# A change to a kernel

A Trainium2 kernel in raw Bass. Each change is traced through the code before it is run; then its result is given, and at the end why.

## The inputs

From the reference program:

~~~python
D_MODEL = 1024
BATCH = 1
SEQ = 512
DEPTH = 1
N_DIFF_HEADS = 4
DIFF_QK_DIM = 64
DIFF_V_DIM = 2 * DIFF_QK_DIM
DIFF_WIDTH = N_DIFF_HEADS * DIFF_V_DIM
N_RET_HEADS = 4
RET_QK_DIM = 64
RET_V_DIM = 2 * RET_QK_DIM
RET_WIDTH = N_RET_HEADS * RET_V_DIM
MIX_WIDTH = DIFF_WIDTH + RET_WIDTH
PROJ_SIZES = (
    N_DIFF_HEADS * 2 * DIFF_QK_DIM,
    N_DIFF_HEADS * 2 * DIFF_QK_DIM,
    DIFF_WIDTH,
    N_RET_HEADS * RET_QK_DIM,
    N_RET_HEADS * RET_QK_DIM,
    RET_WIDTH,
    RET_WIDTH,
)
PROJ_WIDTH = sum(PROJ_SIZES)
PROJ_SPLITS = tuple(int(s) for s in np.cumsum(PROJ_SIZES)[:-1])
ROPE_THETA = 10000.0
Q_BLOCK = 128
RET_CHUNK = 128
RMS_EPS = 1e-5
N_EXPERTS = 32
TOP_K = 4
D_FF_EXPERT = D_MODEL
SWIGLU_LIMIT = 7.0
SWIGLU_ALPHA = 1.702
MOE_BLOCK = 128
kernel_name = 'hybrid_diffattn_retention_moe'
_drawn_inputs = setup_inputs
def setup_inputs(seed: int = 0) -> dict:
    key = jax.random.key(seed)
    ks = jax.random.split(key, 20)
    f32 = jnp.float32
    L = DEPTH
    x = jax.random.normal(ks[0], (BATCH, SEQ, D_MODEL), f32)
    positions = jnp.broadcast_to(jnp.arange(SEQ, dtype=jnp.int32), (BATCH, SEQ))
    norm1_g = 1.0 + 0.02 * jax.random.normal(ks[1], (L, D_MODEL), f32)
    w_in = jax.random.normal(ks[2], (L, D_MODEL, PROJ_WIDTH), f32) * D_MODEL ** -0.5
    lambda_q1 = 0.1 * jax.random.normal(ks[3], (L, DIFF_QK_DIM), f32)
    lambda_k1 = 0.1 * jax.random.normal(ks[4], (L, DIFF_QK_DIM), f32)
    lambda_q2 = 0.1 * jax.random.normal(ks[5], (L, DIFF_QK_DIM), f32)
    lambda_k2 = 0.1 * jax.random.normal(ks[6], (L, DIFF_QK_DIM), f32)
    diff_norm_g = 1.0 + 0.02 * jax.random.normal(ks[7], (L, DIFF_V_DIM), f32)
    ret_norm_g = 1.0 + 0.02 * jax.random.normal(ks[8], (L, N_RET_HEADS, RET_V_DIM), f32)
    w_o = jax.random.normal(ks[9], (L, MIX_WIDTH, D_MODEL), f32) * MIX_WIDTH ** -0.5
    norm2_g = 1.0 + 0.02 * jax.random.normal(ks[10], (L, D_MODEL), f32)
    w_router = jax.random.normal(ks[11], (L, D_MODEL, N_EXPERTS), f32) * D_MODEL ** -0.5
    b_router = 0.01 * jax.random.normal(ks[12], (L, N_EXPERTS), f32)
    w_moe_in = jax.random.normal(ks[13], (L, N_EXPERTS, D_MODEL, 2 * D_FF_EXPERT), f32) * D_MODEL ** -0.5
    b_moe_in = 0.01 * jax.random.normal(ks[14], (L, N_EXPERTS, 2 * D_FF_EXPERT), f32)
    w_moe_out = jax.random.normal(ks[15], (L, N_EXPERTS, D_FF_EXPERT, D_MODEL), f32) * D_FF_EXPERT ** -0.5
    b_moe_out = 0.01 * jax.random.normal(ks[16], (L, N_EXPERTS, D_MODEL), f32)
    norm_f_g = 1.0 + 0.02 * jax.random.normal(ks[17], (D_MODEL,), f32)
    return {'x': x, 'positions': positions, 'norm1_g': norm1_g, 'w_in': w_in,
            'lambda_q1': lambda_q1, 'lambda_k1': lambda_k1,
            'lambda_q2': lambda_q2, 'lambda_k2': lambda_k2,
            'diff_norm_g': diff_norm_g, 'ret_norm_g': ret_norm_g, 'w_o': w_o,
            'norm2_g': norm2_g, 'w_router': w_router, 'b_router': b_router,
            'w_moe_in': w_moe_in, 'b_moe_in': b_moe_in,
            'w_moe_out': w_moe_out, 'b_moe_out': b_moe_out, 'norm_f_g': norm_f_g}
def setup_inputs(seed=0):
    import zlib
    import numpy as np
    out = dict(_drawn_inputs(seed))
    spreads = {}
    factors = {'lambda_q2': 8.0, 'b_moe_in': 8.0, 'b_moe_out': 8.0, 'norm_f_g': 2.881}
    for name, (base, spread) in spreads.items():
        noise = np.random.default_rng([zlib.crc32(name.encode()), seed]).standard_normal(out[name].shape)
        drawn = base * np.exp(spread * noise) if base else spread * noise
        out[name] = __import__('jax').numpy.asarray(drawn.astype(out[name].dtype))
    for name, factor in factors.items():
        out[name] = (out[name] * factor).astype(out[name].dtype)
    return out
~~~

## The kernel

This version passes the check below. Parts that the changes do not touch are left out, as marked.

~~~python
from contextlib import ExitStack
import math
import numpy as np
import concourse.bass as bass
from concourse import mybir
F32 = mybir.dt.float32
F32R = mybir.dt.float32r
BF16 = mybir.dt.bfloat16
I32 = mybir.dt.int32
U32 = mybir.dt.uint32
ALU = mybir.AluOpType
ACT = mybir.ActivationFunctionType
AX_X = mybir.AxisListType.X
P = 128
SEQ = 512
D = 1024
NT = SEQ // P
# ... lines 18 to 22 left out
CQ, CK, CV, CRQ, CRK, CRV, CRG = 0, 512, 1024, 1536, 1792, 2048, 2560
NH = 4
# ... lines 25 to 27 left out
NE = 32
TOPK = 4
# ... lines 30 to 40 left out
DOWN, SECOND = 4, 8
RAW = 6
PARTS = 3
SLOTS = P
# ... lines 45 to 55 stand in the diff
TWO_PI_C = 2 * math.pi - TWO_PI_A - TWO_PI_B
# ... lines 57 to 59 left out
C_IDENT, C_DECAY, C_QDEC, C_KDEC, C_FREQ = 0, 128, 640, 896, 900
C_N = 932
def shape_constants():
# ... lines 63 to 68 left out
    for h in range(NH):
        rel = (r[None, :] - r[:, None]).astype(f)
        at = C_DECAY + ((h % 2) * 2 + h // 2) * P
# ... lines 72 to 79 left out
def build(nc, x, positions, norm1_g, w_in, lambda_q1, lambda_k1, lambda_q2, lambda_k2, diff_norm_g,
# ... lines 81 to 83 left out
    with ctx:
        def sb(name, shape, dt=F32):
            return ctx.enter_context(nc.sbuf_tensor(name, shape, dt))
        def sem(name):
            return ctx.enter_context(nc.semaphore(name))
        def sems(name, n):
            return [sem(f"{name}{i}") for i in range(n)]
        def wait(eng, semaphore, value):
            if not (isinstance(value, int) and value <= 0):
                eng.wait_ge(semaphore, value)
        consts_np, masks_np, chunk_decay_np = shape_constants()
        consts_dram = nc.inline_tensor(consts_np, "shape_consts").ap()
# ... lines 96 to 101 stand in the diff
            pass
        split = sb("split", [P, 2 * PARTS, 2 * HALF], F32R)
        resid = sb("resid", [P, NT, D])
        with nc.sbuf_tensor("operands", [P, 20480], F32R) as operands:
            pass
        work = sb("work", [P, 21504])
        cst = sb("cst", [P, C_N])
        cos_sin = sb("cos_sin", [P, 2, NT, 32])
# ... lines 110 to 117 left out
        chunk_decay = sb("chunk_decay", [P, 2])
        b_router_row = sb("b_router_row", [P, NE])
        stat = sb("stat", [P, 56])
        eps_col = sb("eps_col", [P, 1])
        row_max = sb("row_max", [P, 2, 2])
        row_bias = sb("row_bias", [P, 2, 2])
        row_sum = sb("row_sum", [P, 2, 2])
        row_rec = sb("row_rec", [P, 2, 2])
# ... lines 126 to 139 stand in the diff
            return work[0:rows, a:a + n]
        proj = w(0, NT * PROJ).rearrange("p (i c) -> p i c", i=NT)
        junk1 = w(0, NT * D).rearrange("p (i c) -> p i c", i=NT)
        hT_hi, hT_lo = (operands[:, a:a + KT * SEQ].rearrange("p (k t) -> p k t", k=KT) for a in (12288, 16384))
# ... lines 144 to 146 left out
        qkT = w(12288, 12 * SEQ).rearrange("p (g t) -> p g t", g=12)
# ... lines 148 to 162 left out
        qdT = w(20480, 2 * SEQ).rearrange("p (a t) -> p a t", a=2)
# ... lines 164 to 166 left out
        junk2 = w(16896, D)
# ... lines 168 to 176 stand in the diff
        scatters_upto = w(19824, NE, 1).bitcast(I32)
        earlier = w(7680, NE)
        pass_col = w(7712, 4)
        pass_diag = w(7744, IN_TABLE).bitcast(BF16).rearrange("p (a n) -> p a n", a=2)
# ... lines 181 to 184 left out
        picked = w(20160, NT * NE).rearrange("p (i e) -> p i e", i=NT)
        expo = w(20288, NE)
        gates = w(20320, NT * NE).rearrange("p (i e) -> p i e", i=NT)
# ... lines 188 to 198 stand in the diff
        def halves(a):
            return operands[:, a:a + KT * SLOTS].rearrange("p (k t) -> p k t", k=KT)
        xT_hi, xT_lo, actT_hi, actT_lo = (halves(n * KT * SLOTS) for n in range(4))
# ... lines 202 to 204 left out
        y_rows = w(9728, D)
# ... lines 206 to 213 stand in the diff
                  for a in (0, PARTS))
# ... lines 215 to 218 left out
        bank = [pair[i // 2][:, i % 2, :] for i in range(8)]
# ... lines 220 to 244 left out
        pool_passed = sem("pool_passed")
        early_loaded = sem("early_loaded")
        gather_started = sem("gather_started")
# ... lines 248 to 304 left out
        b_in_rounded = sem("b_in_rounded")
        b_in_split = sem("b_in_split")
        table_ready = sem("table_ready")
        diag_ready = sem("diag_ready")
# ... lines 309 to 314 left out
        tokens_named = sem("tokens_named")
        gf_loaded = sem("gf_loaded")
        rows_cleared = sem("rows_cleared")
        raw_full = sems("raw_full", RAW)
# ... lines 319 to 327 stand in the diff
        xT_lo_made = sem("xT_lo_made")
# ... lines 329 to 333 left out
        actT_hi_made = sem("actT_hi_made")
# ... lines 335 to 344 stand in the diff
        last_part_loaded = sems("last_part_loaded", NT)
# ... lines 346 to 349 left out
        class Chain:
            def __init__(self, eng, semaphore):
                self.eng, self.sem, self.before, self.n = eng, semaphore, 0, 0
            def __call__(self, ins):
                ins.then_inc(self.sem, 1)
                self.n += 1
            def settle(self):
                wait(self.eng, self.sem, self.before + self.n)
# ... lines 358 to 362 left out
        def at(row, e):
            return row[0:1, e:e + 1] if isinstance(e, int) else row[0:1, bass.ds(e, 1)]
# ... lines 365 to 371 left out
        class Step:
            def __init__(self, p, j):
                first = isinstance(p, int) and p == 0 and j < DOWN
# ... lines 375 to 378 left out
        def by_pass(eng, body):
            with eng.Fori(0, BLOCKS) as b:
                first = eng.snap(b * IN_BLOCK + 1)
                with eng.If(first < passes[eng]):
                    with eng.Fori(0, IN_BLOCK) as n:
                        p = eng.snap(first + n)
                        with eng.If(p < passes[eng]):
                            body(p)
        passes = {}
        def load_pass_count(eng):
            eng.wait_ge(table_ready, 2)
            passes[eng] = eng.value_load(at(passes_upto, NE - 1), min_val=1, max_val=MAX_PASSES)
        def after_last(eng):
            return eng.value_load(last_pass[0:1, 0:1], min_val=0, max_val=MAX_PASSES - 1) + 1
# ... lines 393 to 395 left out
        def _(sp):
# ... lines 397 to 415 left out
            def expert_of(p):
                return sp.value_load(at(pass_expert, p), min_val=0, max_val=NE - 1)
            def one_pass(p):
                e, before = expert_of(p), expert_of(p - 1)
                for k in range(QUARTERS):
                    load(p, k, up_chunk(e, 0, k))
                for k in range(QUARTERS):
                    load(p, DOWN + k, down_chunk(before, k))
                for k in range(QUARTERS):
                    load(p, SECOND + k, up_chunk(e, 1, k))
# ... lines 426 to 433 left out
            first = expert_of(0)
            sp.wait_ge(early_loaded, 16 * RAW)
            with sp.If(first < 1):
                for n in range(RAW):
                    sp.sem_inc(raw_full[n], 16)
            with sp.Else():
                for n in range(RAW):
                    sp.dma_start(raw[n], first_chunk(first, n)).then_inc(raw_full[n], 16)
            sp.wait_ge(gather_started, 1)
            for k in range(RAW - QUARTERS, QUARTERS):
                load(0, SECOND + k, up_chunk(first, 1, k))
            by_pass(sp, one_pass)
            done = after_last(sp)
# ... lines 447 to 453 stand in the diff
                if r < TOPK - 1:
                    sp.wait_ge(hi_made, all_used + (-4, -2, 0)[r])
                    sp.sem_inc(sp_passed, 1)
                    sp.wait_ge(lo_made, all_used + (-4, -2, 0)[r])
                    sp.sem_inc(sp_passed, 1)
                else:
                    sp.wait_ge(chunk_used, all_used)
                sp.wait_ge(scattered, rows_out[r])
# ... lines 462 to 474 left out
        def _(pe):
# ... lines 476 to 522 left out
            for g in range(12):
                col = (CQ + g * P if g < 8 else CRQ + (g - 8) * P)
# ... lines 525 to 672 left out
            def gate_transpose(i):
                pe.wait_ge(gates_ready, i + 1)
                pe.transpose(bank[2][0:NE, i * P:(i + 1) * P], gates[:, i, :], ident).then_inc(gates_transposed, 1)
# ... lines 676 to 702 left out
            for j in range(NT):
# ... lines 704 to 715 stand in the diff
                for k in range(KH):
# ... lines 717 to 721 left out
            pe.wait_ge(diag_ready, 1)
# ... lines 723 to 729 stand in the diff
            x_transposes(0, 1)
            load_pass_count(pe)
# ... lines 732 to 763 left out
            def first_half(p, before):
                pe.wait_ge(pick_ready, p + 1)
                if before:
# ... lines 767 to 771 left out
                pe.wait_ge(xT_lo_made, p * 2 + 2)
# ... lines 773 to 779 stand in the diff
                    pe.wait_ge(half_read, p * 2)
                bias_of_half(1)
# ... lines 782 to 788 stand in the diff
                x_transposes(p + 1, 1)
                up(p, 1, 3)
            def one_pass(p):
                first_half(p, True)
                pe.wait_ge(down_banks_free, p)
                pe.wait_ge(actT_lo_made, p * 2 - 1)
                down(p, DOWN, 0)
                down(p, DOWN + 1, 1)
                pe.wait_ge(actT_lo_made, p * 2)
                down(p, DOWN + 2, 2)
                down(p, DOWN + 3, 3)
                second_half(p, True)
# ... lines 801 to 803 left out
            done = after_last(pe)
            pe.wait_ge(down_banks_free, done)
# ... lines 806 to 808 left out
            pe.wait_ge(actT_lo_made, done * 2)
# ... lines 810 to 812 left out
        def _(act):
# ... lines 814 to 870 left out
            def head_squares(outputs, i, first_head):
                for h in range(NH):
                    col = 16 + 2 * NH * i + first_head + h
# ... lines 874 to 939 left out
# ... lines 940 to 945 stand in the diff
                act.wait_ge(raw_full[c.slot], c.fill * 16)
                if not (isinstance(c.number, int) and c.number < PARTS):
                    act.wait_ge(chunk_used, c.number + (1 - PARTS))
                act.copy(hi[c.buffer], raw[c.slot]).then_inc(hi_made, 1)
            def x_hi(p, a):
                act.wait_ge(x_transposed, p * 2 + (a + 1))
                if a == 1 and not (isinstance(p, int) and p == 0):
# ... lines 953 to 955 left out
            def sigmoid(p, g):
                last = Step(p, g * SECOND + QUARTERS - 1)
                act.wait_ge(chunk_used, last.number + 1)
                if not (isinstance(p, int) and p == 0 and g == 0):
# ... lines 960 to 963 left out
            def act_hi(p, g):
                act.wait_ge(act_transposed, p * 2 + (g + 1))
                act.copy(actT_hi[:, g * KH:(g + 1) * KH, :], bank[7].rearrange("p (k t) -> p k t", k=KH))\
# ... lines 967 to 973 stand in the diff
                x_hi(p, 0)
                make_hi(p, 0)
                make_hi(p, 1)
                x_hi(p, 1)
                make_hi(p, 2)
                sigmoid(p - 1, 1)
                make_hi(p, 3)
                make_hi(p, 4)
                make_hi(p, 5)
                act_hi(p - 1, 1)
                make_hi(p, 6)
                sigmoid(p, 0)
                for j in range(7, 11):
                    make_hi(p, j)
                scale_rows(p, DOWN + 3)
                act_hi(p, 0)
                make_hi(p, 11)
            load_pass_count(act)
            act.wait_ge(wo_done, NT)
            act.sem_inc(down_banks_free, 1)
# ... lines 994 to 1006 left out
            done = after_last(act)
# ... lines 1008 to 1015 left out
            for i in range(NT):
                act.wait_ge(sum_ready, TOPK * NT - NT + i + 1)
# ... lines 1018 to 1021 left out
        def _(dve):
            chain = Chain(dve, dve_step)
            dve.memset(eps_col[:, :], EPS).then_inc(eps_set, 1)
            def w_in_lo(c):
                dve.wait_ge(w_hi_made, c + 1)
                s = c % PARTS
                dve.tensor_tensor(w_lo[s], ring[:, c % W_RAW], w_hi[s].bitcast(F32), ALU.subtract).then_inc(w_lo_made, 1)
# ... lines 1029 to 1034 left out
            for k in range(KT):
                dve.wait_ge(hT_hi_made, k + 1)
                dve.scalar_tensor_tensor(hT_lo[:, k, :], bank[k], g1_col[:, k:k + 1], hT_hi[:, k, :].bitcast(F32),
                                         ALU.mult, ALU.subtract).then_inc(hT_lo_made, 1)
# ... lines 1039 to 1060 left out
            dve.tensor_scalar(ang[:, 5], ang[:, 4], -1.0, math.pi / 2, ALU.mult, ALU.add).then_inc(ang_ready, 1)
# ... lines 1062 to 1064 left out
            dve.tensor_reduce(lam[:, 0:2], lam_rows[:, 0::2], AX_X, ALU.add).then_inc(lam_dots, 1)
# ... lines 1066 to 1074 left out
            def rotary(c):
# ... lines 1076 to 1085 left out
                dve.tensor_tensor(halves[1], rope_tmp[:, 2], rope_tmp[:, 3], ALU.add).then_inc(rope_done, 1)
# ... lines 1087 to 1110 left out
            def difference(u):
# ... lines 1112 to 1119 left out
                dve.scalar_tensor_tensor(probs[:, b, 0, 0:n], probs[:, b, 0, 0:n], row_rec[:, b, 0:1],
                                         probs[:, b, 1, 0:n], ALU.mult, ALU.add).then_inc(att_ready, 1)
# ... lines 1122 to 1138 left out
            def states():
                dve.wait_ge(ret_kv, 1)
                for j in range(NT - 1):
                    if j:
                        dve.wait_ge(state_ready, 2 * j)
                    for a in range(2):
# ... lines 1145 to 1148 left out
                        else:
                            dve.scalar_tensor_tensor(state[:, j, a, :], state[:, j - 1, a, :], chunk_decay[:, a:a + 1], kv,
                                                     ALU.mult, ALU.add).then_inc(state_ready, 1)
# ... lines 1152 to 1155 left out
            def gate(i):
# ... lines 1157 to 1171 left out
                dve.sem_inc(mix_ready, 1)
# ... lines 1173 to 1190 left out
            def read_places(i):
                dve.wait_ge(place_ready, i + 1)
# ... lines 1193 to 1200 stand in the diff
                dve.tensor_copy(gateT[:, cols], bank[2][0:NE, cols]).then_inc(gateT_ready, 1)
            def add_bias(i):
                for f in range(2):
# ... lines 1204 to 1207 left out
                    dve.tensor_tensor(half, half, bank[(0, 1, 4, 5)[n % 4]], ALU.add).then_inc(bias_out_ready, 1)
# ... lines 1209 to 1211 left out
            att_norm(3)
# ... lines 1213 to 1219 stand in the diff
                    half = resid[:, i, f * 512:(f + 1) * 512]
                    dve.tensor_tensor(half, half, pair[1 + i % 2][:, f, :], ALU.add).then_inc(x2_ready, 1)
# ... lines 1222 to 1230 left out
            for i in range(NT):
                if i < NT - 1:
                    add_to_residual(i)
# ... lines 1234 to 1239 stand in the diff
                    add_to_residual(i + 1)
# ... lines 1241 to 1247 left out
                dve.tensor_tensor(logits, bank[6][:, 0:NE], b_router_row[:, :], ALU.add).then_inc(logits_read, 1)
# ... lines 1249 to 1258 left out
                for k in range(TOPK):
                    if k == 0:
                        chain(dve.tensor_scalar(picked[:, i, :], expert_id, top8_f[:, 0:1], None, ALU.is_equal))
                    else:
                        chain(dve.scalar_tensor_tensor(picked[:, i, :], expert_id, top8_f[:, k:k + 1], picked[:, i, :],
                                                       ALU.is_equal, ALU.add))
                    chain.settle()
                dve.tensor_copy(picked_bf[:, i, :], picked[:, i, :]).then_inc(picked_ready, 1)
                dve.wait_ge(gate_exp, i + 1)
                chain(dve.tensor_tensor(gates[:, i, :], expo, picked[:, i, :], ALU.mult))
# ... lines 1269 to 1287 stand in the diff
            chain(dve.tensor_scalar(n_passes, expert_count, 0.0, None, ALU.is_gt))
            chain.settle()
            for n in range(SLOTS, SEQ, SLOTS):
                chain(dve.scalar_tensor_tensor(n_passes, expert_count, float(n), n_passes, ALU.is_gt, ALU.add))
                chain.settle()
            chain(dve.tensor_tensor_scan(cum_passes, ones_row, n_passes, 0.0, ALU.mult, ALU.add))
# ... lines 1294 to 1300 stand in the diff
            chain(dve.tensor_reduce(pass_col[:, 0:1], earlier, AX_X, ALU.add))
            chain(dve.tensor_tensor(n_passes, earlier, cum_passes, ALU.mult))
            chain.settle()
            chain(dve.tensor_reduce(pass_col[:, 1:2], n_passes, AX_X, ALU.max))
            chain.settle()
# ... lines 1306 to 1333 stand in the diff
                dve.tensor_tensor(lo[c.buffer], raw[c.slot], hi[c.buffer].bitcast(F32), ALU.subtract).then_inc(lo_made, 1)
            def x_lo(p, a):
                dve.wait_ge(xT_hi_made, p * 2 + (a + 1))
                tiles = slice(a * KH, (a + 1) * KH)
                dve.tensor_tensor(xT_lo[:, tiles, :], bank[6 + a].rearrange("p (k t) -> p k t", k=KH),
                                  xT_hi[:, tiles, :].bitcast(F32), ALU.subtract).then_inc(xT_lo_made, 1)
# ... lines 1340 to 1348 left out
            def act_lo(p, g):
                dve.wait_ge(actT_hi_made, p * 2 + (g + 1))
                tiles = slice(g * KH, (g + 1) * KH)
                dve.tensor_tensor(actT_lo[:, tiles, :], bank[7].rearrange("p (k t) -> p k t", k=KH),
                                  actT_hi[:, tiles, :].bitcast(F32), ALU.subtract).then_inc(actT_lo_made, 1)
            def one_pass(p):
                x_lo(p, 0)
                make_lo(p, 0)
# ... lines 1357 to 1367 stand in the diff
                swiglu(p, 0)
                for j in range(7, 11):
                    make_lo(p, j)
                act_lo(p, 0)
                make_lo(p, 11)
# ... lines 1373 to 1382 stand in the diff
            dve.tensor_tensor(b_in_parts[low, :], b_in_rows[low, :], b_in_parts[low, :].bitcast(F32), ALU.subtract)\
                .then_inc(b_in_split, 1)
            load_pass_count(dve)
            make_lo(0, 0)
# ... lines 1387 to 1396 stand in the diff
            make_lo(0, 10)
# ... lines 1398 to 1401 left out
            def counted_pass(p):
                chain.before = start + (p - 1) * STEPS_PER_PASS
                one_pass(p)
                assert chain.n == STEPS_PER_PASS, chain.n
            by_pass(dve, counted_pass)
            done = after_last(dve)
# ... lines 1408 to 1412 left out
            def add_part(r, i):
                dve.wait_ge(parts_loaded[r] if r < TOPK - 1 else last_part_loaded[i], 16)
# ... lines 1415 to 1418 left out
                dve.tensor_tensor(resid[:, i, :], resid[:, i, :], parts[r][:, i, :], ALU.add).then_inc(sum_ready, 1)
# ... lines 1420 to 1427 left out
            dve.wait_ge(rows_sent, 1)
# ... lines 1429 to 1440 left out
        def _(pool):
# ... lines 1442 to 1470 left out
            pool.dma_start(w_router_sb, w_router.rearrange("a (k p) e -> (a p) k e", p=P)).then_inc(late_loaded[1], 16)
# ... lines 1472 to 1489 stand in the diff
                                 cst[n * NE:(n + 1) * NE, C_IDENT + n * NE:C_IDENT + (n + 1) * NE]).then_inc(experts_listed, 1)
# ... lines 1491 to 1580 stand in the diff
def kernel(**inputs):
# ... lines 1582 to 1595 left out
~~~

## The check

Each version is built for the chip and then run in the instruction-level simulator with its race detector on. The run must end, and the outputs must be finite and agree with the reference within bounds. A version can fail by a data race, a semaphore race, a deadlock, NaN or inf, wrong values, a read of memory that it has not written, or a refusal by the build. The simulator fills memory that was never written with NaN and refuses most reads of bytes that still belong to an earlier tile. The race detector takes semaphore waits and drains, with what follows from them, as order. Queue order serves between TensorE's matmuls and transposes, except in the row-tile case below; on another engine it does not order a compute instruction's write after an earlier compute instruction's read, whatever the distance. It also counts as data races, when nothing orders them, two engines on one PSUM bank and 32-partition quadrant, reads included; two matmuls from different row tiles of one tiling mode into one bank and quadrant; and two Pool instructions in which different Q7 cores both read or both write the same 16 partitions, the cores being counted from each operand's start partition. A wait on an engine's compute instruction covers its earlier compute instructions. Most reads of SBUF or PSUM bytes last written under another tensor's name are refused, padding included.

## Change 1, to the kernel above

~~~diff
--- before.py
+++ after.py
@@ -45,11 +45,11 @@
 MAX_PASSES = SEQ * TOPK // SLOTS + NE - 1
 IN_BLOCK = 8
 BLOCKS = (MAX_PASSES - 1 + IN_BLOCK - 1) // IN_BLOCK
-IN_TABLE = BLOCKS * IN_BLOCK + 2
-STEPS_PER_PASS = 4
-STEPS_TO_ROUTE = 5
+IN_TABLE = BLOCKS * IN_BLOCK + 3
+STEPS_PER_PASS = 2
 ACT_LIMIT = LIMIT / (1.0 + math.exp(-SWI_ALPHA * LIMIT))
-NOWHERE = float(2 * TOPK * SEQ)
+NOWHERE = 2 * TOPK * SEQ
+LIST_ROWS = NE * SEQ
 ROPE_CHUNKS = (0, 1, 2, 3, 6, 7)
 TWO_PI_A = 6.28125
 TWO_PI_B = round((2 * math.pi - TWO_PI_A) * 2.0 ** 20) / 2.0 ** 20
@@ -96,6 +96,7 @@
         masks_dram = nc.inline_tensor(masks_np, "shape_masks").ap()
         chunk_decay_dram = nc.inline_tensor(chunk_decay_np, "chunk_decays").ap()
         h2_dram = nc.dram_tensor("h2_rows", [SEQ, D], F32, kind="Internal").ap()
+        lists_dram = nc.dram_tensor("slot_lists", [LIST_ROWS, 4], I32, kind="Internal").ap()
         y_dram = nc.dram_tensor("expert_rows", [SEQ * TOPK, D], F32, kind="Internal").ap()
         ring = sb("ring", [P, RAW, KT, CW])
         with nc.sbuf_tensor("late_ring", [P, RING - RAW, KT, CW], F32) as late_ring:
@@ -126,14 +127,10 @@
         pass_expert = sb("pass_expert", [1, IN_TABLE], I32)
         passes_upto = sb("passes_upto", [1, NE], I32)
         last_pass = sb("last_pass", [1, 1], I32)
-        pos_cur = sb("pos_cur", [P, NT])
-        slot_from = sb("slot_from", [P, NT])
-        first_cur = sb("first_cur", [P, 1])
-        token_next = sb("token_next", [P, 1], I32)
-        list_next = sb("list_next", [P, 2])
-        list_mid = sb("list_mid", [P, 2])
-        dest_cur = sb("dest_cur", [P, 1], I32)
-        gate_cur = sb("gate_cur", [P, 1])
+        pass_list = sb("pass_list", [1, IN_TABLE], I32)
+        token_next = sb("token_next", [P, 2], I32)
+        list_cur = sb("list_cur", [P, 2], I32)
+        dest_cur, gate_cur = list_cur[:, 0:1], list_cur[:, 1:2].bitcast(F32)
         def slot(n):
             return ring[:, n] if n < RAW else late_ring[:, n - RAW]
         def w(a, n, rows=P):
@@ -168,9 +165,16 @@
         h2_row = proj[:, :, 0:D]
         b_out_rows = w(11008, D, NE)
         gateT = w(7168, SEQ, NE)
-        route = w(18944, NT * NE * 4).rearrange("p (i e c) -> p i e c", i=NT, e=NE)
+        entries = w(18944, NT * TOPK * 4).bitcast(I32).rearrange("p (i r c) -> p i r c", i=NT, r=TOPK)
+        entry_at = w(19008, NT * TOPK).bitcast(I32).rearrange("p (i r) -> p i r", i=NT)
+        of_rank = w(19024, TOPK * NE).rearrange("p (r e) -> p r e", r=TOPK)
+        chosen = w(19152, 2 * TOPK * NE).rearrange("p (a r e) -> p a r e", a=2, r=TOPK)
+        chosen_sum = w(19408, 2 * TOPK).rearrange("p (a r) -> p a r", a=2)
+        nth = w(19416, TOPK)
+        expert_base = w(19424, NE)
+        no_entries = w(4864, LIST_ROWS // P * 4).bitcast(I32)
         slot_of = w(19456, NT * NE).rearrange("p (i e) -> p i e", i=NT)
-        pass_first = w(19584, IN_TABLE)
+        pass_step = w(19584, IN_TABLE, 1)
         cum_passes = w(19680, NE)
         n_passes = w(19712, NE)
         expert_count = w(19744, NE)
@@ -188,11 +192,8 @@
         rank = w(20448, NE)
         picked_bf = w(20480, NT * NE // 2).bitcast(BF16).rearrange("p (i e) -> p i e", i=NT)
         ones_row = w(20544, NE)
-        token_id = w(20576, NT)
-        token_row = w(20580, NT)
         expert_id = w(20608, NE)
         rstat = w(20640, 16)
-        slot_id = w(20992, SLOTS)
         pass_number = w(21120, 1)
         expert_rows = w(21128, NE, 2 * NE)
         junk_out = w(8192, D)
@@ -206,8 +207,6 @@
         b_in_parts = operands[:, 4096:4096 + 2 * FF]
         gf_row = w(12288, D)
         x_rows = w(13312, D)
-        onehot = operands[:, 16384:16384 + NT * P].rearrange("p (i s) -> p i s", i=NT)
-        route_cur = operands[:, 16896:16896 + NT * 4].rearrange("p (i c) -> p i c", i=NT)
         pick_bias = operands[:, 6144:6144 + SLOTS]
         raw = [ring[:, s].rearrange("p k c -> p (k c)").rearrange("p (k c) -> p k c", c=HALF) for s in range(RAW)]
         hi, lo = ([split[:, s].rearrange("p (k c) -> p k c", c=HALF) for s in range(a, a + PARTS)]
@@ -319,9 +318,6 @@
         hi_made = sem("hi_made")
         lo_made = sem("lo_made")
         chunk_used = sem("chunk_used")
-        onehot_ready = sem("onehot_ready")
-        list_ready = sem("list_ready")
-        idx_ready = sem("idx_ready")
         gathered = sem("gathered")
         x_transposed = sem("x_transposed")
         xT_hi_made = sem("xT_hi_made")
@@ -335,10 +331,12 @@
         actT_lo_made = sem("actT_lo_made")
         down_banks_free = sem("down_banks_free")
         experts_listed = sem("experts_listed")
-        route_step = sem("route_step")
-        route_ready = sem("route_ready")
-        lists_kept = sem("lists_kept")
         scattered = sem("scattered")
+        entries_cleared = sem("entries_cleared")
+        entries_ready = sem("entries_ready")
+        entries_placed = sem("entries_placed")
+        tokens_loaded = sem("tokens_loaded")
+        list_loaded = sem("list_loaded")
         rows_sent = sem("rows_sent")
         root_warm = sem("root_warm")
         parts_loaded = sems("parts_loaded", TOPK - 1)
@@ -447,7 +445,7 @@
             last = expert_of(done - 1)
             for k in range(QUARTERS):
                 load(done, k, down_chunk(last, k))
-            rows_out = [sp.value_load(at(scatters_upto, NE - TOPK + r), min_val=0, max_val=16 * MAX_PASSES)
+            rows_out = [sp.value_load(at(scatters_upto, NE - TOPK + r), min_val=16, max_val=16 * MAX_PASSES + 16)
                         for r in range(TOPK)]
             all_used = sp.snap(done * CHUNKS)
             for r in range(TOPK):
@@ -704,12 +702,6 @@
                 mm = pe.matmul(bank[7][:, 64:64 + NE], ones_bf[:, :], picked_bf[:, j, :],
                                start=(j == 0), stop=(j == NT - 1))
             mm.then_inc(place_ready, 1)
-            def token_list(p):
-                pe.wait_ge(onehot_ready, p + 1)
-                for i in range(NT):
-                    mm = pe.matmul(bank[6][:, 0:4], onehot[:, i, :], route_cur[:, i, :],
-                                   start=(i == 0), stop=(i == NT - 1))
-                mm.then_inc(list_ready, 1)
             def x_transposes(p, a):
                 if a == 0:
                     pe.wait_ge(gathered, 16 * (p + 1))
@@ -723,7 +715,6 @@
             pe.matmul(bank[7][:, 128:128 + 2 * (IN_TABLE)], ones_bf[:, :],
                       pass_diag.rearrange("p a n -> p (a n)"), start=True, stop=True).then_inc(pass_rows, 1)
             bias_product(2)
-            token_list(0)
             bias_product(3)
             pe.wait_ge(table_ready, 2)
             x_transposes(0, 0)
@@ -773,7 +764,6 @@
                 up(p, 0, 2)
                 if before:
                     act_transposes(p - 1, 1)
-                token_list(p + 1)
                 up(p, 0, 3)
             def second_half(p, before):
                 if before:
@@ -782,7 +772,6 @@
                 up(p, 1, 0)
                 act_transposes(p, 0)
                 up(p, 1, 1)
-                pe.wait_ge(idx_ready, p + 2)
                 x_transposes(p + 1, 0)
                 up(p, 1, 2)
                 pe.wait_ge(actT_lo_made, p * 2 + 1)
@@ -940,6 +929,7 @@
             act.wait_ge(b_in_shifted, 1)
             act.wait_ge(h2_ready, NT)
             act.wait_ge(h2_stored, 16 * NT)
+            act.wait_ge(entries_cleared, 16)
             act.copy(b_in_parts[0:2 * NE, :], b_in_rows).then_inc(b_in_rounded, 1)
             def make_hi(p, j):
                 c = Step(p, j)
@@ -967,7 +957,7 @@
                     .then_inc(actT_hi_made, 1)
             def scale_rows(p, j):
                 act.wait_ge(chunk_used, Step(p, j).number + 1)
-                act.wait_ge(lists_kept, p + 1)
+                act.wait_ge(list_loaded, p * 16)
                 act.activation(y_rows.rearrange("p (f c) -> p f c", f=2), pair[2][:, :, :], ACT.Copy, scale=gate_cur[:, 0:1])\
                     .then_inc(down_banks_free, 1)
             def one_pass(p):
@@ -1193,8 +1183,18 @@
                 dve.scalar_tensor_tensor(slot_of[:, i, :], bank[7][:, 0:NE], 1.0, picked[:, i, :], ALU.add, ALU.mult)\
                     .then_inc(place_read, 1)
                 dve.wait_ge(place_read, i + 1)
-                chain(dve.tensor_scalar(slot_of[:, i, :], slot_of[:, i, :], -1.0, None, ALU.add))
-                chain.settle()
+                chain(dve.tensor_tensor(slot_of[:, i, :], slot_of[:, i, :], expert_base, ALU.add))
+                chain.settle()
+            def place_entries(i):
+                for a, of_expert_at in enumerate((slot_of, gates)):
+                    chain(dve.tensor_tensor(chosen[:, a], of_rank, of_expert_at[:, i, :].unsqueeze(1).to_broadcast([P, TOPK, NE]),
+                                            ALU.mult))
+                chain.settle()
+                chain(dve.tensor_reduce(chosen_sum, chosen, AX_X, ALU.add))
+                chain.settle()
+                dve.tensor_copy(entry_at[:, i, :], chosen_sum[:, 0, :]).then_inc(entries_ready, 1)
+                dve.tensor_copy(entries[:, i, :, 2].bitcast(F32), chosen_sum[:, 1, :]).then_inc(entries_ready, 1)
+                dve.wait_ge(entries_ready, 2 * (i + 1))
             def copy_gates(n):
                 dve.wait_ge(gates_transposed, 2 * n + 2)
                 cols = slice(2 * n * P, 2 * (n + 1) * P)
@@ -1213,7 +1213,7 @@
             mix_evict(1)
             gate(2)
             gate(3)
-            dve.wait_ge(tokens_named, 6)
+            dve.wait_ge(tokens_named, 9)
             def add_to_residual(i):
                 dve.wait_ge(wo_done, i + 1)
                 for f in range(2):
@@ -1234,6 +1234,7 @@
                     h2_norm(i)
                 if i:
                     read_places(i - 1)
+                    place_entries(i - 1)
                 dve.wait_ge(h2_transposed, 2 * i + 2)
                 dve.tensor_copy(mixT[:, i % 2, 4:8, :], bank[7].rearrange("p (k t) -> p k t", k=4)).then_inc(h2T_by_dve, 1)
                 if i == NT - 2:
@@ -1269,19 +1270,16 @@
                 chain(dve.tensor_tensor_scan(rank, ones_row, picked[:, i, :], 0.0, ALU.mult, ALU.add))
                 chain.settle()
                 chain(dve.tensor_reduce(rstat[:, 1:2], gates[:, i, :], AX_X, ALU.add))
-                chain(dve.tensor_tensor(rank, rank, picked[:, i, :], ALU.subtract))
+                chain(dve.tensor_tensor(rank, rank, picked[:, i, :], ALU.mult))
                 chain.settle()
                 chain(dve.reciprocal(rstat[:, 2:3], rstat[:, 1:2]))
-                chain(dve.tensor_scalar(route[:, i, :, 0], rank, token_id[:, i:i + 1], -NOWHERE, ALU.add, ALU.add))
-                chain(dve.tensor_scalar(route[:, i, :, 1], ones_row, token_row[:, i:i + 1], None, ALU.mult))
+                chain(dve.tensor_tensor(of_rank, rank.unsqueeze(1).to_broadcast([P, TOPK, NE]),
+                                        nth.unsqueeze(2).to_broadcast([P, TOPK, NE]), ALU.is_equal))
                 chain.settle()
                 dve.tensor_scalar(gates[:, i, :], gates[:, i, :], rstat[:, 2:3], None, ALU.mult).then_inc(gates_ready, 1)
                 dve.wait_ge(gates_ready, i + 1)
-                chain(dve.tensor_copy(route[:, i, :, 2].bitcast(F32R), gates[:, i, :]))
-                chain.settle()
-                chain(dve.tensor_tensor(route[:, i, :, 3], gates[:, i, :], route[:, i, :, 2], ALU.subtract))
-                chain.settle()
             read_places(NT - 1)
+            place_entries(NT - 1)
             dve.wait_ge(place_ready, NT + 1)
             dve.tensor_copy(expert_count, bank[7][:, 64:64 + NE]).then_inc(table_ready, 1)
             dve.wait_ge(table_ready, 1)
@@ -1294,7 +1292,7 @@
             chain.settle()
             chain(dve.tensor_copy(passes_upto[:, :], cum_passes[0:1, :]))
             chain(dve.tensor_scalar(last_pass[:, :], cum_passes[0:1, NE - 1:NE], -1.0, None, ALU.add))
-            chain(dve.tensor_scalar(scatters_upto, cum_passes[0:1, :], 16.0, None, ALU.mult))
+            chain(dve.tensor_scalar(scatters_upto, cum_passes[0:1, :], 16.0, 16.0, ALU.mult, ALU.add))
             dve.wait_ge(h2_ready, NT)
             chain(dve.tensor_scalar(earlier, cum_passes, pass_number, None, ALU.is_le))
             chain.settle()
@@ -1306,28 +1304,17 @@
             chain(dve.tensor_tensor(pass_col[:, 2:3], pass_number, pass_col[:, 1:2], ALU.subtract))
             chain.settle()
             near = cst[:, C_IDENT:C_IDENT + IN_TABLE]
-            chain(dve.tensor_scalar(pass_diag[:, 0, :], near, pass_col[:, 0:1], None, ALU.mult))
-            dve.tensor_scalar(pass_diag[:, 1, :], near, pass_col[:, 2:3], None, ALU.mult).then_inc(diag_ready, 1)
+            chain(dve.tensor_scalar(pass_diag[:, 0, :], near, pass_col[:, 0:1], float(NE - 1), ALU.mult, ALU.min))
+            dve.tensor_scalar(pass_diag[:, 1, :], near, pass_col[:, 2:3], float(SEQ // SLOTS - 1), ALU.mult, ALU.min)\
+                .then_inc(diag_ready, 1)
             dve.wait_ge(pass_rows, 1)
-            chain(dve.tensor_scalar(pass_first, bank[7][:, 128 + IN_TABLE:128 + 2 * (IN_TABLE)],
-                                    float(SLOTS), None, ALU.mult))
-            dve.tensor_scalar(pass_expert[:, :], bank[7][0:1, 128:128 + IN_TABLE], float(NE - 1), None, ALU.min).then_inc(table_ready, 1)
+            chain(dve.tensor_scalar(pass_step, bank[7][0:1, 128 + IN_TABLE:128 + 2 * IN_TABLE], float(SLOTS), None, ALU.mult))
+            chain.settle()
+            chain(dve.scalar_tensor_tensor(pass_list[:, :], bank[7][0:1, 128:128 + IN_TABLE], float(SEQ), pass_step,
+                                           ALU.mult, ALU.add))
+            dve.tensor_copy(pass_expert[:, :], bank[7][0:1, 128:128 + IN_TABLE]).then_inc(table_ready, 1)
             dve.wait_ge(table_ready, 2)
             chain.settle()
-            def slots_one_hot(p):
-                wait(dve, list_ready, p)
-                dve.wait_ge(route_ready, p + 1)
-                dve.tensor_tensor(onehot, slot_id.unsqueeze(1).to_broadcast([P, NT, SLOTS]),
-                                  slot_from[:, :].unsqueeze(2).to_broadcast([P, NT, SLOTS]), ALU.is_equal)\
-                    .then_inc(onehot_ready, 1)
-            def read_list(p):
-                dve.wait_ge(list_ready, p + 1)
-                wait(dve, gathered, 16 * p)
-                wait(dve, lists_kept, p)
-                chain(dve.tensor_scalar(list_next[:, 0:1], bank[6][:, 0:1], NOWHERE, None, ALU.add))
-                chain(dve.tensor_reduce(list_next[:, 1:2], bank[6][:, 2:4], AX_X, ALU.add))
-                chain.settle()
-                dve.tensor_scalar(token_next[:, :], bank[6][:, 1:2], NOWHERE, None, ALU.add).then_inc(idx_ready, 1)
             def make_lo(p, j):
                 c = Step(p, j)
                 dve.wait_ge(hi_made, c.number + 1)
@@ -1357,11 +1344,9 @@
                 make_lo(p, 1)
                 x_lo(p, 1)
                 make_lo(p, 2)
-                slots_one_hot(p + 1)
                 swiglu(p - 1, 1)
                 make_lo(p, 3)
                 make_lo(p, 4)
-                read_list(p + 1)
                 make_lo(p, 5)
                 act_lo(p - 1, 1)
                 make_lo(p, 6)
@@ -1373,10 +1358,8 @@
             copy_gates(1)
             add_bias(1)
             dve.wait_ge(b_in_rounded, 1)
-            slots_one_hot(0)
             for still in (b_in_parts[2 * NE:P, :], pick_bias[2 * NE:P, :]):
                 dve.memset(still.bitcast(F32), 0.0).then_inc(b_in_split, 1)
-            read_list(0)
             add_bias(2)
             add_bias(3)
             low = slice(NE, 2 * NE)
@@ -1387,10 +1370,8 @@
             x_lo(0, 0)
             make_lo(0, 1)
             x_lo(0, 1)
-            slots_one_hot(1)
             make_lo(0, 2)
             make_lo(0, 3)
-            read_list(1)
             make_lo(0, 8)
             make_lo(0, 9)
             swiglu(0, 0)
@@ -1472,18 +1453,24 @@
             for n in range(2):
                 pool.dma_start(b_in_rows[n * NE:(n + 1) * NE, :], b_moe_in[0]).then_inc(late_loaded[2], 16)
             pool.dma_start(b_out_rows, b_moe_out[0]).then_inc(late_loaded[3], 16)
-            pool.iota(token_id, [[TOPK * P, NT]], base=0, channel_multiplier=TOPK,
+            pool.iota(no_entries, [[0, LIST_ROWS // P * 4]], base=NOWHERE, channel_multiplier=0).then_inc(tokens_named, 1)
+            pool.wait_ge(tokens_named, 1)
+            pool.memset(no_entries.rearrange("p (n c) -> p n c", c=4)[:, :, 2].bitcast(F32), 0.0).then_inc(tokens_named, 1)
+            pool.iota(entries[:, :, :, 0], [[P, NT], [0, TOPK]], base=0, channel_multiplier=1).then_inc(tokens_named, 1)
+            pool.iota(entries[:, :, :, 1], [[TOPK * P, NT], [1, TOPK]], base=0, channel_multiplier=TOPK)\
+                .then_inc(tokens_named, 1)
+            pool.iota(nth, [[1, TOPK]], base=1, channel_multiplier=0,
                       allow_small_or_imprecise_dtypes=True).then_inc(tokens_named, 1)
-            pool.iota(token_row, [[P, NT]], base=-int(NOWHERE), channel_multiplier=1,
+            pool.iota(expert_base, [[SEQ, NE]], base=-1, channel_multiplier=0,
                       allow_small_or_imprecise_dtypes=True).then_inc(tokens_named, 1)
+            pool.wait_ge(tokens_named, 2)
+            pool.dma_start(lists_dram.rearrange("(p n) c -> p (n c)", p=P), no_entries).then_inc(entries_cleared, 16)
             pool.iota(expert_id, [[1, NE]], base=0, channel_multiplier=0,
-                      allow_small_or_imprecise_dtypes=True).then_inc(tokens_named, 1)
-            pool.iota(slot_id, [[1, SLOTS]], base=0, channel_multiplier=0,
                       allow_small_or_imprecise_dtypes=True).then_inc(tokens_named, 1)
             pool.iota(pass_number, [[1, 1]], base=0, channel_multiplier=1,
                       allow_small_or_imprecise_dtypes=True).then_inc(tokens_named, 1)
             pool.memset(ones_row, 1.0).then_inc(tokens_named, 1)
-            pool.wait_ge(tokens_named, 6)
+            pool.wait_ge(tokens_named, 9)
             for n in range(2):
                 wait(pool, experts_listed, n)
                 pool.tensor_copy(expert_rows[n * NE:(n + 1) * NE, :],
@@ -1491,90 +1478,87 @@
             pool.wait_ge(experts_listed, 2)
             pool.wait_ge(late_loaded[2], 32)
             pool.tensor_scalar(b_in_rows[:, 1::2], b_in_rows[:, 1::2], 1.0, None, ALU.add).then_inc(b_in_shifted, 1)
+            def place_entries(i):
+                pool.wait_ge(entries_ready, 2 * (i + 1))
+                for r in range(TOPK):
+                    pool.indirect_dma_start(out=lists_dram, in_=entries[:, i, r, :], in_offset=None,
+                                            out_offset=bass.IndirectOffsetOnAxis(ap=entry_at[:, i, r:r + 1], axis=0))\
+                        .then_inc(entries_placed, 16)
+            pool.wait_ge(entries_cleared, 16)
+            for i in range(NT - 1):
+                place_entries(i)
             pool.wait_ge(logits_ready, NT)
             pool.memset(x_rows, 0.0).then_inc(rows_cleared, 1)
             pool.wait_ge(rows_cleared, 1)
             pool.wait_ge(h2_stored, 16 * NT)
             pool.dma_start(gf_row, for_all_partitions(norm_f_g)).then_inc(gf_loaded, 16)
-            chain = Chain(pool, route_step)
-            def col(m, n):
-                return m[:, n:n + 1] if isinstance(n, int) else m[:, bass.ds(n, 1)]
-            def of(ap, e):
-                return ap[:, :, e:e + 1] if isinstance(e, int) else ap[:, :, bass.ds(e, 1)]
             def expert_of(p):
                 return pool.value_load(at(pass_expert, p), min_val=0, max_val=NE - 1)
-            def prepare_list(p, e):
-                if not (isinstance(p, int) and p == 0):
-                    pool.wait_ge(list_ready, p)
-                    pool.sem_inc(pool_passed, 1)
-                chain(pool.tensor_copy(first_cur[:, :], col(pass_first, p)))
-                chain(pool.tensor_copy(route_cur.unsqueeze(2), of(route, e)))
-                chain(pool.tensor_copy(pos_cur[:, :].unsqueeze(2), of(slot_of, e)))
-                chain.settle()
-                pool.sem_inc(pool_passed, 1)
-                pool.tensor_scalar(slot_from[:, :], pos_cur[:, :], first_cur[:, 0:1], None, ALU.subtract)\
-                    .then_inc(route_ready, 1)
+            def list_of(p):
+                row = pool.value_load(at(pass_list, p), min_val=0, max_val=LIST_ROWS - SLOTS)
+                return lists_dram[bass.ds(row, SLOTS), :]
             def pick(p, e):
                 if not (isinstance(p, int) and p == 0):
                     pool.wait_ge(chunk_used, Step(p - 1, SECOND).number + 1)
                     pool.sem_inc(pool_passed, 1)
-                pool.tensor_copy(pick_bias[0:2 * NE, :], col(expert_rows, e).to_broadcast([2 * NE, SLOTS]))\
+                pool.tensor_copy(pick_bias[0:2 * NE, :], expert_rows[:, e:e + 1].to_broadcast([2 * NE, SLOTS])
+                                 if isinstance(e, int) else expert_rows[:, bass.ds(e, 1)].to_broadcast([2 * NE, SLOTS]))\
                     .then_inc(pick_ready, 1)
-            def gather(p):
-                pool.wait_ge(idx_ready, p + 1)
+            def load_tokens(p, n):
+                if n is None:
+                    pool.wait_ge(gathered, 16 * p)
+                    pool.sem_inc(pool_passed, 1)
+                c = n or 0
+                pool.dma_start(token_next[:, c:c + 1], list_of(p)[:, 0:1]).then_inc(tokens_loaded, 16)
+            def load_list(p):
+                pool.wait_ge(scattered, (p + 1) * 16)
+                pool.sem_inc(pool_passed, 1)
+                pool.dma_start(list_cur[:, :], list_of(p)[:, 1:3]).then_inc(list_loaded, 16)
+            def gather(p, n=0):
+                pool.wait_ge(tokens_loaded, 16 * (p + 1))
                 wait(pool, x_transposed, 2 * p)
                 pool.sem_inc(pool_passed, 1)
                 pool.indirect_dma_start(out=x_rows, out_offset=None, in_=h2_dram,
-                                        in_offset=bass.IndirectOffsetOnAxis(ap=token_next[:, 0:1], axis=0),
-                                        bounds_check=SEQ - 1, oob_is_err=False)\
-                    .then_inc(gathered, 16)
+                                        in_offset=bass.IndirectOffsetOnAxis(ap=token_next[:, n:n + 1], axis=0),
+                                        bounds_check=SEQ - 1, oob_is_err=False).then_inc(gathered, 16)
             def scatter(p):
                 pool.wait_ge(down_banks_free, p + 2)
                 pool.sem_inc(pool_passed, 1)
                 pool.indirect_dma_start(out=y_dram, in_=y_rows, in_offset=None,
-                                        out_offset=bass.IndirectOffsetOnAxis(ap=dest_cur[:, 0:1], axis=0),
+                                        out_offset=bass.IndirectOffsetOnAxis(ap=dest_cur, axis=0),
                                         bounds_check=SEQ * TOPK - 1, oob_is_err=False).then_inc(scattered, 16)
-            def keep_lists(cur):
-                if cur:
-                    chain(pool.tensor_copy(dest_cur[:, :], list_mid[:, 0:1]))
-                    chain(pool.tensor_copy(gate_cur[:, :], list_mid[:, 1:2]))
-                    chain.settle()
-                    pool.sem_inc(pool_passed, 1)
-                pool.tensor_copy(list_mid[:, :], list_next[:, :]).then_inc(lists_kept, 1)
             def one_pass(p):
                 following = expert_of(p + 1)
-                prepare_list(p + 1, following)
-                gather(p + 1)
                 scatter(p - 1)
                 pick(p + 1, following)
-                pool.wait_ge(scattered, p * 16)
-                pool.sem_inc(pool_passed, 1)
-                keep_lists(True)
-            pool.wait_ge(table_ready, 2)
-            first = expert_of(0)
-            prepare_list(0, first)
-            pool.wait_ge(experts_listed, 2)
-            pool.wait_ge(b_in_rounded, 1)
-            pick(0, first)
-            gather(0)
-            pool.sem_inc(gather_started, 1)
-            load_pass_count(pool)
-            keep_lists(False)
-            following = expert_of(1)
-            prepare_list(1, following)
-            gather(1)
-            pool.wait_ge(lists_kept, 1)
-            keep_lists(True)
-            pick(1, following)
-            start = chain.n
-            chain.n = 0
-            def counted_pass(p):
-                chain.before = start + (p - 1) * STEPS_TO_ROUTE
-                one_pass(p)
-                assert chain.n == STEPS_TO_ROUTE, chain.n
-            by_pass(pool, counted_pass)
-            scatter(after_last(pool) - 1)
-            pool.sem_inc(rows_sent, 1)
+                load_list(p)
+                load_tokens(p + 2, None)
+                gather(p + 2)
+            with nc.allow_non_contiguous_dma(reason="a few hundred words"):
+                place_entries(NT - 1)
+                pool.sem_inc(scattered, 16)
+                pool.wait_ge(table_ready, 2)
+                pool.wait_ge(entries_placed, 16 * NT * TOPK)
+                load_tokens(0, 0)
+                load_tokens(1, 1)
+                first = expert_of(0)
+                gather(0)
+                pool.sem_inc(gather_started, 1)
+                pool.wait_ge(experts_listed, 2)
+                pool.wait_ge(b_in_rounded, 1)
+                pick(0, first)
+                load_pass_count(pool)
+                load_list(0)
+                gather(1, 1)
+                load_tokens(2, None)
+                following = expert_of(1)
+                pick(1, following)
+                gather(2)
+                by_pass(pool, one_pass)
+                done = after_last(pool)
+                scatter(done - 1)
+                pool.sem_inc(rows_sent, 1)
+                pool.wait_ge(gathered, 16 * (done + 2))
 _INS = ["x", "positions", "norm1_g", "w_in", "lambda_q1", "lambda_k1", "lambda_q2", "lambda_k2", "diff_norm_g",
         "ret_norm_g", "w_o", "norm2_g", "w_router", "b_router", "w_moe_in", "b_moe_in", "w_moe_out", "b_moe_out",
         "norm_f_g"]
~~~

### Trace

1. The diff, in order.
- Constants: `IN_TABLE` 50 to 51 (`MAX_PASSES` 47, `BLOCKS` 6), `STEPS_PER_PASS` 2, `NOWHERE` int 4096, `LIST_ROWS` 16384.
- `lists_dram` [16384, 4] int32 is added.
- `pass_list`, two-column `token_next` and `list_cur` replace the list buffers; `dest_cur` and `gate_cur` are its columns.
- New `work` views: `entries`, `entry_at`, `of_rank`, `chosen`, `chosen_sum`, `nth`, `expert_base`, `no_entries`, `pass_step`.
- Semaphores: the one-hot ones go; `entries_cleared`, `entries_ready`, `entries_placed`, `tokens_loaded`, `list_loaded` come.
- SP: bounds of `rows_out` rise by 16. PE: `token_list` and the `idx_ready` wait go. ACT: waits on `entries_cleared` and `list_loaded`.
- DVE: `place_entries`, `of_rank`, clamps, `pass_list`; the one-hot work goes.
- Pool: fills, clears and places lists, loads token and list columns, gathers two passes ahead.

2. Space in `work`: `entries` 18944–19008, `entry_at` to 19024, `of_rank` to 19152, `chosen` to 19408, `chosen_sum` to 19416, `nth` to 19420, `expert_base` 19424–19456, then `slot_of`. None overlap. `pass_step` ends at 19635, below 19680. `pass_diag` has 51 words, which is 2×51 bf16. `no_entries` is 4864–5376. The earlier users of 4864 and 18944, and Pool's wait before the iotas, are left out. `entries` column 3 has no printed writer, though the scatters carry it; the loads read only `[:, 0:1]` and `[:, 1:3]`. Whether earlier stages wrote those words of `work` is unseen.

3. `tokens_named`: iota 1, memset 2, two `entries` iotas 4, `nth` 5, `expert_base` 6, then `expert_id`, `pass_number`, `ones_row` 9. DVE and Pool wait for 9. The memset follows a wait for 1 and the clearing DMA a wait for 2, all increments from one engine in order. An empty row holds token 4096, destination 4096, gate 0, so both bounds checks (511 and 2047) skip it.

4. Are the list indices right? `rank` is an inclusive scan times `picked`, so chosen experts hold 1 to 4; `of_rank` compares with `nth` 1 to 4. For a chosen expert `slot_of` is (position+1) + 512e−1 = 512e+position. The others are multiplied by 0. The maximum, 16383, is exact in fp32. `place_entries(i - 1)` runs in trip i before `of_rank` is rewritten, so trip 1 uses rank rows of tile 0, trip 3 those of tile 2, and the call after the loop those of tile 3. Each read of `chosen` or `of_rank` is followed by `chain.settle()` before the next write, and the `chosen_sum` reads by `dve.wait_ge(entries_ready, 2 * (i + 1))`.

5. Table. For a pass past the end the count 32 clamps to 31 and the step to 3, giving 31·512+384 = 16256 = `LIST_ROWS - SLOTS`. The furthest index is `done`+1 ≤ 48, below 51. `pass_list` has one PSUM input and one SBUF input, which is legal. It precedes the `tensor_copy` that raises `table_ready`, so `table_ready` 2 covers it.

6. Does the extra 16 on `scattered` agree everywhere printed? `pool.sem_inc(scattered, 16)` makes scatter p bring it to 16(p+2). `load_list(p)` waits for 16(p+1), hence for scatter p−1. `scatters_upto` is now 16·cum+16, and SP's bounds follow.

7. `list_cur`: `scale_rows(p)` scales pass p−1 and waits `list_loaded` 16p, met by `load_list(0..p-1)`. `load_list(p)` overwrites it only after scatter p−1, which waited `down_banks_free` p+1, raised by that same `scale_rows(p)`. For p=1: `list_loaded` 16, banks 2, scatter 0, `scattered` 32, then the next load. `y_rows` is safe too: `load_list(p-1)` had waited for scatter p−2. The last trip needs `done` list loads, and there are `done`.

8. Can the new look-ahead deadlock? Before the loop, `gather(1, 1)` needs `x_transposed` 2 from PE's opening transposes; SP is released by `gather_started` after `gather(0)`. `pick(1)` precedes `gather(2)`, which needs `x_transposed` 4 from pass 0's second half; that needs gather 1 only. In trip p, `scatter(p-1)` needs PE to run the down product of pass p, whose pick and list came a trip earlier. The final wait, 16(done+2), equals the gathers 0 to done+1. No cycle appears.

9. DVE's removed block took two chain steps (`read_list`), so 4 becomes 2. The waits on `list_ready`, `onehot_ready` and `idx_ready` went with their increments in the printed lines.

10. DRAM order of the lists: `pool.wait_ge(entries_cleared, 16)` precedes the scatters, and `pool.wait_ge(entries_placed, 16 * NT * TOPK)` asks for all 256, so no partial count decides a read. The sixteen scatters go to distinct rows; they are unordered with each other, which matters only if a detector takes the whole tensor.

11. Now `tokens_loaded`. The opening issues `load_tokens(0, 0)` and `load_tokens(1, 1)` one after the other, each `.then_inc(tokens_loaded, 16)`. With n given, `if n is None:` is skipped, so no wait stands between them. Then `gather(0)` does `pool.wait_ge(tokens_loaded, 16 * (p + 1))`, which is 16, while up to 32 can arrive. Does 16 mean that column 0 landed?

12. The Trainium skill, on DMA semaphores, states that a DMA's increment of 16 is one per SDMA engine, that the engines finish independently, and that with two DMAs in flight on one semaphore the wait for the first can be filled by the second's early increments; it asks for one semaphore per in-flight slot. It adds that two DMAs through one engine are not ordered in completion. So eight increments of load 0 and eight of load 1, or all of load 1, meet the wait, and `gather(0)` may read `token_next[:, 0:1]` unwritten. Neither `gather_started` nor `expert_of(0)` closes it, since both are Pool's own steps.

13. Does the same shape recur? `gather(1, 1)` waits for 32 with exactly two loads issued: full count, sound. `load_tokens(2, None)` first waits `gathered` 32, by which time both loads are over; `gather(2)` waits for 48. In the loop `load_tokens(p + 2, None)` waits `gathered` 16(p+2), leaving one load in flight. Only the first wait is ambiguous.

14. Weighing: the counts, indices and reuse of `list_cur` hold. The ambiguous first wait on `tokens_loaded` stands on every run, as the wait of 16 with two unordered increments of 16. It is met before any pass starts. Next, less sure, come overlap findings among concurrent scatters and unseen earlier users of `work`. The forecast is a semaphore race at `gather(0)`; a pass remains possible if the checker treats the two loads of one queue as ordered.

Verdict before the run: it fails with a semaphore race (chance of passing: 27 in 100).

### Result

The version failed with a semaphore race.

~~~text
SemaphoreRace: Pool (I-4753) waits for semaphore $237 tokens_loaded >= 16, which can be met by Pool (I-4728) (incremented it to 16) and also by Pool (I-4742) (incremented it to 32): on hardware the wait may pass after either.
~~~

## Trying a fix

Steps 11 and 12 already found this fault: I-4728 is the DMA of `load_tokens(0, 0)`, I-4742 that of `load_tokens(1, 1)`, and I-4753 the wait for 16 on `tokens_loaded` inside `gather(0)`. Issuing the second load after `gather(0)` leaves that wait one possible source.

~~~diff
--- before.py
+++ after.py
@@ -1541,8 +1541,8 @@
                 pool.wait_ge(entries_placed, 16 * NT * TOPK)
                 load_tokens(0, 0)
-                load_tokens(1, 1)
                 first = expert_of(0)
                 gather(0)
                 pool.sem_inc(gather_started, 1)
+                load_tokens(1, 1)
                 pool.wait_ge(experts_listed, 2)
                 pool.wait_ge(b_in_rounded, 1)
~~~

The second load's increments now follow the wait for 16, and `gather(1, 1)` still waits for the full 32. Later loads each follow a wait on `gathered`, so no count changes. The second load may overlap `gather(0)`, but they use different columns of `token_next`. The main risk is a fault hidden so far: the unordered scatters into `lists_dram`, the unprinted users of `work`, or a wait inside the pass loop. Chance of passing: 72 in 100.

The patched version stopped with an error in the simulator.

~~~text
RuntimeError: Attempt to update semaphore #233 scattered in software dma but it must start at 0 and instead its value is 16
~~~

### A second try, on top of the first

The first try's cause held and its race is gone; another fault that it hid now shows. The message says that semaphore #233, `scattered`, holds 16 when a software DMA first updates it, where it must start at 0. The 16 comes from the change's `pool.sem_inc(scattered, 16)`; the first updating DMA is the indirect one of `scatter(0)`, in trip 1. The Trainium skill, on DMA semaphores, likewise asks for 0 at first use. The offset served only to give `load_list(0)` a count to wait for. Without it scatter p ends at 16(p+1), so `load_list(p)`, which needs scatter p-1, must wait for 16p and for nothing when p is 0. `scatters_upto` and the bounds of `rows_out` lose the same 16. No other printed Pool DMA semaphore is raised by hand.

~~~diff
--- before.py
+++ after.py
@@ -446,5 +446,5 @@
             for k in range(QUARTERS):
                 load(done, k, down_chunk(last, k))
-            rows_out = [sp.value_load(at(scatters_upto, NE - TOPK + r), min_val=16, max_val=16 * MAX_PASSES + 16)
+            rows_out = [sp.value_load(at(scatters_upto, NE - TOPK + r), min_val=0, max_val=16 * MAX_PASSES)
                         for r in range(TOPK)]
             all_used = sp.snap(done * CHUNKS)
@@ -1293,5 +1293,5 @@
             chain(dve.tensor_copy(passes_upto[:, :], cum_passes[0:1, :]))
             chain(dve.tensor_scalar(last_pass[:, :], cum_passes[0:1, NE - 1:NE], -1.0, None, ALU.add))
-            chain(dve.tensor_scalar(scatters_upto, cum_passes[0:1, :], 16.0, 16.0, ALU.mult, ALU.add))
+            chain(dve.tensor_scalar(scatters_upto, cum_passes[0:1, :], 16.0, None, ALU.mult))
             dve.wait_ge(h2_ready, NT)
             chain(dve.tensor_scalar(earlier, cum_passes, pass_number, None, ALU.is_le))
@@ -1512,5 +1512,5 @@
                 pool.dma_start(token_next[:, c:c + 1], list_of(p)[:, 0:1]).then_inc(tokens_loaded, 16)
             def load_list(p):
-                pool.wait_ge(scattered, (p + 1) * 16)
+                wait(pool, scattered, p * 16)
                 pool.sem_inc(pool_passed, 1)
                 pool.dma_start(list_cur[:, :], list_of(p)[:, 1:3]).then_inc(list_loaded, 16)
@@ -1537,5 +1537,4 @@
             with nc.allow_non_contiguous_dma(reason="a few hundred words"):
                 place_entries(NT - 1)
-                pool.sem_inc(scattered, 16)
                 pool.wait_ge(table_ready, 2)
                 pool.wait_ge(entries_placed, 16 * NT * TOPK)
~~~

`scattered` is now raised by the scatter DMAs alone and starts at 0. `load_list(1)` waits for 16, met by scatter 0; SP's last wait is 16 times the number of passes, which equals the scatters issued. Each scatter still follows the wait for the one before, so no count is ambiguous. What remains is a fault later in the loop or in the tail, since the run had stopped at the first scatter. Chance of passing: 77 in 100.

The patched version passed the check.

The run confirms both repairs together, in the simulator; the patched version was not run on a chip. They cure both faults: load 1 is issued only after the wait for 16 on load 0, and `scattered` starts at 0 with its counts kept in step. The look-ahead and the lists in DRAM stay. What is given up is the overlap of the two opening token loads. The hunks of the second patch were tested only together.

## Why change 1 failed

The Trainium skill, on DMA semaphores, decides the first fault: the 16 is one increment from each of 16 SDMA engines that finish independently, so two DMAs in flight on one semaphore can fill each other's count.

Before the change no token loads existed: `gather(p)` waited on `idx_ready`, raised by a DVE instruction and not by a DMA.

The second fault falls under a rule in the same skill's advice on DMAs: a DMA's semaphore must be 0 at its first DMA use. Before the change the scatters alone raised `scattered`, and a wait for `p * 16` counted them. An offset kept in step at every reader makes the arithmetic agree, yet the starting value is still wrong. The patch removes the offset at its source and at each reader.

A chip can be harmed by the first fault as well: `gather(0)` may take its row indices from `token_next[:, 0:1]` before all of them have landed. That is not run.

The trace in hindsight. Steps 11 and 12 found the first fault. One case in step 12 goes too far: "all of load 1" would not leave column 0 unwritten, since an engine's increment lands only after that engine's earlier writes, and both loads post on all 16 engines. The mixed count, some increments from each load, is the hazard. Step 13's recount also holds: the waits for 32 and 48 each ask for everything issued.

Step 6 missed the second fault. It asked whether the readers of `scattered` agree with the extra 16, and they do, but not whether a DMA may start on a semaphore that already holds 16. Step 14 then counted those numbers among the things that hold.

One detail in step 5 is false for the indices read. It says that past the end "the step to 3" is the clamp. The step is the pass number minus the total, so indices `done` and `done`+1 give 0 and 1. The bound 16256 still holds.

Steps 2 and 10 left doubts about earlier users of `work`, column 3 of `entries` and the sixteen concurrent scatters. The patched version keeps those lines and passes, which settles them for the simulator. The deadlock question of step 8 is settled there too, with the second load moved and the offset gone.

To carry over. When a change issues several DMAs on one semaphore, compare each wait's value with every increment that can arrive by then. An increment that the wait does not count is safe when it is ordered after the wait, or after the increments that the wait counts; if it is ordered after neither, the wait does not show which DMA landed. Check too that a semaphore raised by software DMAs, here Pool's, still holds 0 when its first DMA is issued; an offset that every reader allows for does not make it legal.
